# A change to a kernel

A Trainium2 kernel in raw Bass. Each change is traced through the code before it is run; then its result is given, and at the end why.

## The inputs

From the reference program:

~~~python
D_MODEL = 1024
BATCH = 1
SEQ = 256
DEPTH = 1
DA_HEADS = 4
DA_HEAD_DIM = 64
DA_WIDTH = DA_HEADS * 2 * DA_HEAD_DIM
SB_HEADS = 8
SB_HEAD_DIM = 64
SB_WIDTH = SB_HEADS * SB_HEAD_DIM
ROPE_THETA = 10000.0
Q_BLOCK = 128
IN_SIZES = (DA_WIDTH, DA_WIDTH, DA_WIDTH, SB_WIDTH, SB_WIDTH, SB_WIDTH, D_MODEL, D_MODEL)
IN_WIDTH = 3 * DA_WIDTH + 3 * SB_WIDTH + 2 * D_MODEL
N_EXPERTS = 32
TOP_K = 4
D_FF = D_MODEL
SWIGLU_LIMIT = 7.0
SWIGLU_ALPHA = 1.702
MOE_BLOCK = 256
NORM_EPS = 1e-5
kernel_name = "hybrid_diffattn_stickbreak_moe"
_drawn_inputs = setup_inputs
def setup_inputs(seed: int = 0) -> dict:
    key = jax.random.key(seed)
    ks = jax.random.split(key, 24)
    f32 = jnp.float32
    L, D, E, F = DEPTH, D_MODEL, N_EXPERTS, D_FF
    def nrm(k, shape, scale):
        return jax.random.normal(k, shape, f32) * scale
    return {
        "x": nrm(ks[0], (BATCH, SEQ, D), 1.0),
        "norm_mix_g": 1.0 + nrm(ks[1], (L, D), 0.01),
        "w_in": nrm(ks[2], (L, D, IN_WIDTH), D ** -0.5),
        "lambda_q1": nrm(ks[3], (L, DA_HEAD_DIM), 0.1),
        "lambda_k1": nrm(ks[4], (L, DA_HEAD_DIM), 0.1),
        "lambda_q2": nrm(ks[5], (L, DA_HEAD_DIM), 0.1),
        "lambda_k2": nrm(ks[6], (L, DA_HEAD_DIM), 0.1),
        "da_subln_g": 1.0 + nrm(ks[7], (L, 2 * DA_HEAD_DIM), 0.01),
        "w_da_out": nrm(ks[8], (L, DA_WIDTH, D), DA_WIDTH ** -0.5),
        "w_sb_out": nrm(ks[9], (L, SB_WIDTH, D), SB_WIDTH ** -0.5),
        "w_o": nrm(ks[10], (L, D, D), D ** -0.5),
        "norm_ffn_g": 1.0 + nrm(ks[11], (L, D), 0.01),
        "w_router": nrm(ks[12], (L, D, E), D ** -0.5),
        "b_router": nrm(ks[13], (L, E), 0.01),
        "w_gate": nrm(ks[14], (L, E, D, F), D ** -0.5),
        "b_gate": nrm(ks[15], (L, E, F), 0.01),
        "w_up": nrm(ks[16], (L, E, D, F), D ** -0.5),
        "b_up": nrm(ks[17], (L, E, F), 0.01),
        "w_down": nrm(ks[18], (L, E, F, D), F ** -0.5),
        "b_down": nrm(ks[19], (L, E, D), 0.01),
        "norm_final_g": 1.0 + nrm(ks[20], (D,), 0.01),
    }
def setup_inputs(seed=0):
    import zlib
    import numpy as np
    out = dict(_drawn_inputs(seed))
    spreads = {}
    factors = {'lambda_q2': 25.781,
     'da_subln_g': 3.667,
     'b_gate': 21.592,
     'b_up': 31.649,
     'b_down': 51.857,
     'norm_final_g': 200.0,
     'norm_ffn_g': 3.603,
     'b_router': 2.703}
    for name, (base, spread) in spreads.items():
        noise = np.random.default_rng([zlib.crc32(name.encode()), seed]).standard_normal(out[name].shape)
        drawn = base * np.exp(spread * noise) if base else spread * noise
        out[name] = __import__('jax').numpy.asarray(drawn.astype(out[name].dtype))
    for name, factor in factors.items():
        out[name] = (out[name] * factor).astype(out[name].dtype)
    return out
~~~

## The kernel

This version passes the check below. Parts that the changes do not touch are left out, as marked.

~~~python
from contextlib import ExitStack
import numpy as np
import concourse.bass as bass
import concourse.mybir as mybir
from concourse.alu_op_type import AluOpType as ALU
F32 = mybir.dt.float32
BF16 = mybir.dt.bfloat16
I32 = mybir.dt.int32
ACT = mybir.ActivationFunctionType
AX = mybir.AxisListType
P = 128
T = 256
NT = T // P
D = 1024
KC = D // P
HD = 64
HEADS = 8
DA_HEADS = 4
W512 = 512
E = 32
# ... lines 21 to 24 left out
PAIRS = E // 2
PAIRS_PER_ITER = 2
# ... lines 27 to 33 stand in the diff
ROWS2 = 2 * D
FIRST_COLS = T + W512
# ... lines 36 to 41 left out
Q_SCALE = HD ** -0.5
# ... lines 43 to 55 left out
    for at in (1, T + 2):
# ... lines 57 to 67 left out
class Steps:
    def __init__(self, engine, semaphore, base=0):
        self.engine, self.semaphore, self.base, self.n = engine, semaphore, base, 0
    def step(self, instruction):
        instruction.then_inc(self.semaphore, 1)
        self.n += 1
    def settle(self):
# ... lines 75 to 86 stand in the diff
HALVED = 5
def build(nc, x_d, first_d, lam_q1, lam_k1, lam_q2, lam_k2, subln_g, norm_ffn_g, w_router, b_router, b_gate, b_up,
          b_down4, norm_final_g, head_d, experts_d, const_d, out_d):
    ctx = ExitStack()
    with ctx:
        def sb(name, cols, dt=F32):
            return ctx.enter_context(nc.sbuf_tensor(name, [P, cols], dt))
        def sem(name):
            return ctx.enter_context(nc.semaphore(name))
        ring = sb("ring", SLOTS_AT_ALL * SLOT_COLS)
        def whole(s):
            at = SLOT_OF.index(s)
            return ring[:, at * SLOT_COLS:(at + 1) * SLOT_COLS]
        def unit(m):
            return ring[:, 2 * m * SLOT_COLS:2 * (m + 1) * SLOT_COLS]
        def slot(s, rows, cols):
            return whole(s).rearrange("p (c n) -> p c n", c=rows)
# ... lines 104 to 145 left out
        hT = r_a1[:, :].rearrange("p (c t) -> p c t", c=KC)
        mixT = hT
        spare = whole(0)
        b_sum3, b_sum2, b_sum4 = (spare[:, k * D:(k + 1) * D].rearrange("p (c n) -> p c n", c=4) for k in range(3))
# ... lines 150 to 157 stand in the diff
        sga = r_a2[:, :].rearrange("p (c t) -> p c t", c=KC)
        hTr = [r[:, :].rearrange("p (c t) -> p c t", c=KC) for r in (xT_r, g_r)]
        xT = xT_r[:, :].rearrange("p (c s) -> p c s", c=KC)
        kbT = r_kv[:, 0:1024].rearrange("p (c t) -> p c t", c=4)
        vb3 = r_kv[:, 1024:2048].rearrange("p (a n) -> p a n", a=NT)
        gfin = whole(SLOT_OF[0])[:, 0:D]
        xg = whole(SLOT_OF[0])[:, D:2 * D]
        qaT = r_qa[:, 1024:2048].rearrange("p (c t) -> p c t", c=4)
        sgb = r_qa[:, :].rearrange("p (c t) -> p c t", c=KC)
        braw = r_ob[:, 0:2 * BQ].rearrange("p (w n) -> p w n", w=2)
        bpart = [r[:, lo:lo + BQ].bitcast(BF16).rearrange("p (w n) -> p w n", w=2)
# ... lines 169 to 174 stand in the diff
        aT = r_w[:, 4 * BLOCKS:8 * BLOCKS].rearrange("p (h n) -> p h n", h=4)
        pb = r_w[:, 0:HEADS * BLOCKS].rearrange("p (h n) -> p h n", h=HEADS)
# ... lines 177 to 210 left out
        left = carve(r_va, W512 + 72, NT * (E + 4)).rearrange("p (a e) -> p a e", a=NT)
# ... lines 212 to 216 left out
        sq_junk = r_va[:, 0:W512].bitcast(BF16)
        ones_row = sb("ones_row", 2)[:, :]
# ... lines 219 to 224 stand in the diff
        slot_loaded = [sem(f"slot_loaded{s}") for s in range(SLOTS_AT_ALL)]
        unit_loaded = [sem(f"unit_loaded{m}") for m in range(UNITS)]
        third_even = sem("third_even")
        ld_first, last_rows = [sem(f"ld_first{c}") for c in range(KC)], sem("last_rows")
        load_used = sem("load_used")
        early_rows, first_rows_used = sem("early_rows"), sem("first_rows_used")
        early_half = [sem(f"early_half{p}") for p in range(HALVED)]
# ... lines 232 to 234 left out
        ld_bd4, ld_gfin, ld_bias, ld_bias3 = sem("ld_bd4"), sem("ld_gfin"), sem("ld_bias"), sem("ld_bias3")
        ld_gffn = sem("ld_gffn")
        stored = sem("stored")
        const_cast, zeroed = sem("const_cast"), sem("zeroed")
        dve_own, act_own = sem("dve_own"), sem("act_own")
        rstd_ready = sem("rstd_ready")
        squared, summed, sum_spread, rooted, hg_ready, h_ready = (sem(n) for n in (
            "squared", "summed", "sum_spread", "rooted", "hg_ready", "h_ready"))
        lam_dot, lam_exp = sem("lam_dot"), sem("lam_exp")
        step_done = sem("step_done")
# ... lines 245 to 250 stand in the diff
        da_s, da_read, da_nm, da_e, da_w = sem("da_s"), sem("da_read"), sem("da_nm"), sem("da_e"), sem("da_w")
        da_t, da_wt, da_o, da_ssq = sem("da_t"), sem("da_wt"), sem("da_o"), sem("da_ssq")
        da_var, da_std, on_ready, tro, oT_act, oT_dve = (sem(n) for n in (
            "da_var", "da_std", "on_ready", "tro", "oT_act", "oT_dve"))
        yb_done, ya_done, mix_ready, wo_done, x1 = (sem(n) for n in ("yb_done", "ya_done", "mix_ready", "wo_done", "x1"))
        tx_done, hTr_dve, hTr_act, rt_done = (sem(n) for n in ("tx_done", "hTr_dve", "hTr_act", "rt_done"))
# ... lines 257 to 272 left out
        head_v = head_d.rearrange("(u p) n -> u p n", p=P)
        experts_v = experts_d.rearrange("(u p) n -> u p n", p=P)
        def rounds_after_first(engine, body, before=None, resume=None):
# ... lines 276 to 288 left out
        def _(sp_):
# ... lines 290 to 305 left out
            def later_loads():
                sp_.dma_start(br[:, :], b_router[0].partition_broadcast(P)).then_inc(ld_router, 16)
                sp_.dma_start(wr3, w_router.rearrange("(c p) e -> p c e", c=KC)).then_inc(ld_router, 16)
                sp_.wait_ge(bias_parts, 5)
                for k in range(3):
                    for q in range(P // E):
# ... lines 312 to 318 stand in the diff
                    for a in range(NT):
# ... lines 320 to 332 stand in the diff
                sp_.dma_start(whole(SLOT_OF[p]), experts_v[row][:, cols]
                              ).then_inc(unit_loaded[m] if odd else slot_loaded[SLOT_OF[p]], 16)
            def load_columns(row, p, lo, hi, loaded):
                at = (p % 2) * SLOT_COLS
                sp_.dma_start(whole(SLOT_OF[p])[:, lo:hi], experts_v[row][:, at + lo:at + hi]).then_inc(loaded, 16)
# ... lines 338 to 346 left out
            def load_iteration(i, it, opening=False, closing=False):
                for q in range(PAIRS_PER_ITER):
# ... lines 349 to 351 left out
                    for m in range(UNITS):
# ... lines 353 to 362 left out
                        for p in (2 * m, 2 * m + 1):
                            if i is None and p < HALVED:
                                sp_.wait_ge(first_rows_used, p + 1)
                                load_columns(row, p, 0, SLOT_COLS // 2, early_half[p])
                                sp_.wait_ge(load_used, n * LOADS_PER_PAIR + p + 1)
# ... lines 368 to 370 left out
                            sp_.wait_ge(load_used, n * LOADS_PER_PAIR + p + 1)
                            if n == PAIRS - 1 and p == LOADS_PER_PAIR - 1:
# ... lines 373 to 381 stand in the diff
                if SLOT_OF[p] == 10:
                    load_columns(UNITS - 1, LOADS_PER_PAIR - 1, SLOT_COLS // 2, SLOT_COLS, early_rows)
            sp_.wait_ge(*slot_free[SLOT_OF[LOADS_PER_PAIR - 1]])
            load_columns(UNITS - 1, LOADS_PER_PAIR - 1, 0, SLOT_COLS // 2, unit_loaded[UNITS - 1])
            sp_.wait_ge(rt_done, 2)
            sp_.dma_start(bd4, b_down4).then_inc(ld_bd4, 16)
# ... lines 388 to 402 left out
        def _(pool):
# ... lines 404 to 415 left out
            for k in (1, 2):
                own.settle()
                own.step(nc.gpsimd.tensor_tensor(braw, braw, bpart[k - 1], ALU.subtract))
# ... lines 419 to 434 stand in the diff
                pool.wait_ge(y_added, half + 1)
                nc.gpsimd.tensor_tensor(xg[:, cols], x3[:, 0, cols], gfin[:, cols], ALU.mult).then_inc(fin_g, 1)
        @block.scalar
        def _(act):
# ... lines 439 to 450 left out
            nc.scalar.activation(roots, bank(0)[:, 0:T], ACT.Sqrt, scale=1.0 / D, bias=eps).then_inc(rooted, 1)
            act.wait_ge(lam_dot, 2)
            nc.scalar.activation(lam4[:, 2:4], lam4[:, 0:2], ACT.Exp).then_inc(lam_exp, 1)
            def wait_step(i):
                act.wait_ge(step_done, i + 1)
            def pair_banks(i):
# ... lines 457 to 468 stand in the diff
                z = bank(4, 4).rearrange("p (h n) -> p h n", h=4)
                nc.scalar.activation(left_over[:, :, 1:T + 1], z[:, :, 0:T], ACT.Sigmoid, scale=-1.0)
                nc.scalar.activation(left_over[:, :, T + 2:SEG], z[:, :, T:BLOCKS], ACT.Sigmoid,
                                     scale=-1.0).then_inc(sb_f, 1)
                nc.scalar.activation(zb, z[:, :, 0:BLOCKS], ACT.Sigmoid).then_inc(sb_beta, 1)
            def stick_turned(g):
                act.wait_ge(sb_t, g + 1)
                nc.scalar.copy(aT, bank(4, 4).rearrange("p (h n) -> p h n", h=4)[:, :, 0:BLOCKS]).then_inc(sb_aT, 1)
            def stick_out(g):
                act.wait_ge(sb_o, g + 1)
# ... lines 479 to 496 stand in the diff
                    nc.scalar.activation(pb[:, h, 0:T], pb[:, h, 0:T], ACT.Exp, bias=nmx[:, h, 0:1],
                                         accum_out=den[:, h, 0:1])
# ... lines 499 to 505 stand in the diff
                for hd, a in ((hd, a) for hd in heads for a in range(NT)):
                    c0 = (hd % 2) * T + a * P
                    junk = 2 * (hd % 2) + a
                    last = nc.scalar.activation(r_tb[:, junk * P:(junk + 1) * P], bank(6 + hd // 2)[:, c0:c0 + P],
                                                ACT.Square,
                                                accum_out=ossq[:, 2 * hd + a:2 * hd + a + 1])
# ... lines 512 to 519 stand in the diff
                nc.scalar.copy(wT[:, hd % 2, :], bank(4 + hd % 2)[:, 0:BLOCKS]).then_inc(da_wt, 1)
            head_squares((0, 1))
            act.wait_ge(da_ssq, 1)
# ... lines 523 to 528 stand in the diff
            def router_input(a, b):
# ... lines 530 to 598 left out
        def _(dve):
# ... lines 600 to 643 left out
            def wait_step(i):
                dve.wait_ge(step_done, i + 1)
            def pair_banks(i):
                return ps[:, (i % 2) * 2 * W512:((i % 2) * 2 + 2) * W512]
            wait_step(QB)
# ... lines 649 to 723 stand in the diff
                    s = bank(4 + (h + 1) % 4)
# ... lines 725 to 733 left out
            def diff_weights(heads):
                for hd in heads:
                    h1, h2 = 2 * hd, 2 * hd + 1
                    dve.wait_ge(da_e, h2 + 1)
                    own.step(nc.vector.reciprocal(rden[:, h1:h2 + 1, :], den[:, h1:h2 + 1, :]))
                    own.settle()
                    own.step(nc.vector.tensor_scalar(c2[:, hd, :], rden[:, h2, :], lamv[:, 1:2], None, ALU.mult))
                    own.settle()
                    spans = ((0, T), (T, BLOCKS))
                    for a, (lo, hi) in enumerate(spans):
                        own.step(nc.vector.tensor_scalar(pb[:, h2, lo:hi], pb[:, h2, lo:hi], c2[:, hd, a:a + 1], None,
                                                         ALU.mult))
                    own.settle()
                    for a, (lo, hi) in enumerate(spans):
                        last = nc.vector.scalar_tensor_tensor(out=pb[:, h1, lo:hi], in0=pb[:, h1, lo:hi],
# ... lines 749 to 759 stand in the diff
            own.step(nc.vector.reciprocal(orstd, ossq))
            own.settle()
            for hd in range(DA_HEADS):
                for a in range(NT):
                    c0 = (hd % 2) * T + a * P
                    last = nc.vector.tensor_scalar(on3[:, a, hd * P:(hd + 1) * P], bank(6 + hd // 2)[:, c0:c0 + P],
                                                   orstd[:, 2 * hd + a:2 * hd + a + 1], None, ALU.mult)
            last.then_inc(on_ready, 1)
# ... lines 768 to 774 stand in the diff
                                                 r_qa[:, b * W512:(b + 1) * W512], ALU.mult))
            for b in range(4):
                dve.wait_ge(ya_done, b + 1)
# ... lines 778 to 974 left out
            for a in range(NT):
# ... lines 976 to 980 left out
                for half in range(2):
                    cols = slice(half * W512, (half + 1) * W512)
                    nc.vector.scalar_tensor_tensor(out=x3[:, a, cols], in0=x3[:, a, cols], scalar=rstd[:, a:a + 1],
                                                   in1=gfin[:, cols], op0=ALU.mult, op1=ALU.mult).then_inc(fin_done, 1)
        @block.tensor
# ... lines 986 to 1039 stand in the diff
                mm(bank(0)[:, 0:T], ones, sums[0], start=True, stop=True).then_inc(sum_spread, 1)
            def project_first():
# ... lines 1042 to 1049 left out
            def stick_scores(g):
                for hh in (0, 2):
                    pair = [(2 * g + hh // 2, slice(j * HD, (j + 1) * HD), bank(4 + hh + j)) for j in range(2)]
                    for c, rows, z in pair:
                        mm(z[:, 0:T], qbT[rows, c, 0:P], kbT[rows, c, :], start=True, stop=True)
                    for c, rows, z in pair:
                        mm(z[:, T:BLOCKS], qbT[rows, c, P:T], kbT[rows, c, P:T], start=True, stop=True).then_inc(sb_z, 1)
            def stick_turn(g):
                if g == 0:
                    pe.wait_ge(ld_id, 16)
                pe.wait_ge(sb_a, g + 1)
                for hh in range(4):
                    for k in range(3):
                        last = nc.tensor.transpose(bank(4 + hh)[:, k * P:(k + 1) * P], zb[:, hh, k * P:(k + 1) * P], ident)
                last.then_inc(sb_t, 1)
            def stick_values(g):
                pe.wait_ge(sb_aT, g + 1)
                for hh in (0, 2):
                    pair = [(j, 4 * g + j, bank(4)[j % 2 * HD:(j % 2 + 1) * HD, (j // 2) * T:(j // 2 + 1) * T])
                            for j in (hh, hh + 1)]
                    for j, h, o in pair:
                        mm(o, vb3[:, 1, h * HD:(h + 1) * HD], aT[:, j, P:BLOCKS], start=True, stop=False)
                    for j, h, o in pair:
                        last = mm(o[:, 0:P], vb3[:, 0, h * HD:(h + 1) * HD], aT[:, j, 0:P], start=False, stop=True)
                last.then_inc(sb_o, 1)
            pe.wait_ge(zeroed, 1)
# ... lines 1076 to 1095 stand in the diff
                if g == 0:
                    pe.wait_ge(sb_ev, 2)
                else:
                    pe.wait_ge(da_read, 4)
                heads = [(slice(h * (HD // 2), (h + 1) * (HD // 2)), bank(4 + (4 * g + h + 1) % 4)) for h in range(4)]
                for keys, cols, queries in ((slice(0, T), slice(0, T), slice(0, P)),
                                            (slice(P, T), slice(T, BLOCKS), slice(P, T))):
                    for w in range(2):
                        for rows, s in heads:
                            last = mm(s[:, cols], qaT[rows, 2 * g + w, queries], kaT[rows, 2 * g + w, keys],
# ... lines 1106 to 1113 stand in the diff
                    pe.wait_ge(da_wt, hd - 1)
                else:
                    pe.wait_ge(da_read, HEADS)
# ... lines 1117 to 1120 left out
            def first_weights():
                transpose_weights(0)
                transpose_weights(1)
            def head_values(hd):
                pe.wait_ge(da_wt, hd + 1)
                o = bank(6 + hd // 2)[:, (hd % 2) * T:(hd % 2 + 1) * T]
                w = wT[:, hd % 2, :]
                v = va3[:, :, hd * P:(hd + 1) * P]
# ... lines 1129 to 1135 stand in the diff
            head_values(1)
            transpose_weights(3)
# ... lines 1138 to 1145 stand in the diff
                    for a in range(NT):
                        c0 = (hd % 2) * T + a * P
                        last = nc.tensor.transpose(bank(4 + hd // 2)[:, c0:c0 + P], on3[:, a, hd * P:(hd + 1) * P],
# ... lines 1149 to 1155 stand in the diff
                                  heads[:, c, :], start=c == 0, stop=c == 3)
                    if j % 2:
# ... lines 1158 to 1167 left out
            def router_transposes(a, halves):
                for b in halves:
                    for c in range(4):
                        lo = (4 * b + c) * P
# ... lines 1172 to 1178 left out
            def router_transposes_quarter(k):
                pe.wait_ge(x1, 3 + k)
                for c in (2 * k, 2 * k + 1):
                    last = nc.tensor.transpose(bank(7)[:, c * P:(c + 1) * P], x3[:, 1, W512 + c * P:W512 + (c + 1) * P],
# ... lines 1183 to 1189 stand in the diff
                    last = mm(bank(half), mixT[:, j, 0:P], out_weights(j, half), start=j == 0, stop=j == KC - 1)
            last.then_inc(wo_done, 1)
# ... lines 1192 to 1273 left out
            def expert_iteration(i, it, opening=False, closing=False):
                for q in range(PAIRS_PER_ITER):
# ... lines 1276 to 1278 left out
                    def loaded(m):
                        s = SLOT_OF[m]
                        if opening and q == 1 and m < HALVED:
                            pe.wait_ge(early_half[m], 16)
# ... lines 1283 to 1289 stand in the diff
                        else:
                            if m == 0:
# ... lines 1292 to 1403 left out
    for n, step in enumerate(STEP_OF_SLOT):
        c0 = STEP_COLS[step]
        if step in (QA, KA):
# ... lines 1407 to 1411 left out
    for half in range(2):
# ... lines 1413 to 1454 left out
~~~

## The check

Each version is built for the chip and then run in the instruction-level simulator with its race detector on. The run must end, and the outputs must be finite and agree with the reference within bounds. A version can fail by a data race, a semaphore race, a deadlock, NaN or inf, wrong values, a read of memory that it has not written, or a refusal by the build. The simulator fills memory that was never written with NaN and refuses most reads of bytes that still belong to an earlier tile. The race detector takes semaphore waits and drains, with what follows from them, as order. Queue order serves between TensorE's matmuls and transposes, except in the row-tile case below; on another engine it does not order a compute instruction's write after an earlier compute instruction's read, whatever the distance. It also counts as data races, when nothing orders them, two engines on one PSUM bank and 32-partition quadrant, reads included; two matmuls from different row tiles of one tiling mode into one bank and quadrant; and two Pool instructions in which different Q7 cores both read or both write the same 16 partitions, the cores being counted from each operand's start partition. A wait on an engine's compute instruction covers its earlier compute instructions. Most reads of SBUF or PSUM bytes last written under another tensor's name are refused, padding included.

## Change 1, to the kernel above

~~~diff
--- before.py
+++ after.py
@@ -27,7 +27,6 @@
 ITERS = PAIRS // PAIRS_PER_ITER
 SLOTS_AT_ALL = 12
 SLOT_COLS = 4096
-HEAD_RING = 8
 HEAD_LOADS = 14
 LOADS_PER_PAIR = 12
 LOADS_PER_ITER = PAIRS_PER_ITER * LOADS_PER_PAIR
@@ -75,12 +74,20 @@
         self.engine.wait_ge(self.semaphore, self.base + self.n)
 QB, KB, VB, QA, KA, VA, GA0, GA1, GB0, GB1 = range(10)
 STEP_OF_SLOT = [QB, KB, VB, QA, KA, VA, GA0, GA1, GB0, GB1]
-STEP_SLOT = {QB: 0, KB: 1, VB: 2, QA: 3, KA: 4, VA: 5, GA0: 6, GA1: 7, GB0: 8, GB1: 9}
+HEAD_SLOT = {1: 1, 2: 2, 3: 3, 4: 4, 5: 5, 6: 6, 7: 7, 8: 1, 9: 2, 10: 3, 11: 5, 12: 4, 13: 6}
+HEAD_BEFORE = {8: KB, 9: VB, 10: QA, 11: VA, 12: KA, 13: GA0}
+HEAD_ORDER = (1, 2, 3, 5, 6, 7, 4, 8, 9, 10, 12, 11, 13)
+SEVEN = [VB, QA, KA, VA, GA0, GA1, GB0, GB1]
+def head_turn(n):
+    return 2 if n in HEAD_BEFORE else 1
+def seven_banks(k):
+    b = 2 * (k % 2)
+    return (b, 0), (b + 1, 0), (b, T)
 STEP_COLS = {QA: 0, KA: 512, VA: 1024, QB: 1536, KB: 2048, VB: 2560, GA0: 3072, GA1: 3584, GB0: 4096, GB1: 4608}
 DVE_STEPS_PER_ITER = 6
 SC_PER_PAIR = 4
 SC_AHEAD = SC_PER_PAIR - 1
-SLOT_OF = [6, 7, 0, 8, 1, 9, 2, 3, 10, 4, 5, 11]
+SLOT_OF = [7, 1, 8, 0, 2, 9, 3, 5, 10, 4, 6, 11]
 assert sorted(SLOT_OF) == list(range(SLOTS_AT_ALL))
 UNITS = LOADS_PER_PAIR // 2
 START_FILL = 8
@@ -150,8 +157,9 @@
         a_sum1, a_sum2 = (spare[:, 3 * D + k * W512:3 * D + (k + 1) * W512].rearrange("p (c t) -> p c t", c=4)
                           for k in range(2))
         a_sum3, a_sum4 = (r_o[:, k * W512:(k + 1) * W512].rearrange("p (c t) -> p c t", c=4) for k in range(2))
-        def blocks_of(w):
-            return [[w[:, 4 * i:4 * i + 4, j * T:(j + 1) * T] for j in range(2)] for i in range(2)]
+        def blocks_of(i):
+            w = slot(HEAD_SLOT[i], KC, W512)
+            return [[w[:, 4 * a:4 * a + 4, b * T:(b + 1) * T] for b in range(2)] for a in range(2)]
         g_s = o_s = g_r[:, :]
         u_s = sg_s = r_va[:, :]
         qbT = r_a2[:, 0:1024].rearrange("p (c t) -> p c t", c=4)
@@ -169,6 +177,12 @@
                  for r, lo in ((r_tb, 0), (r_wt, 0), (r_wt, BQ))]
         kaT = r_ka[:, :].rearrange("p (c t) -> p c t", c=4)
         va3 = r_va[:, :].rearrange("p (a n) -> p a n", a=NT)
+        step_out = {VB: vb3, VA: va3, QA: qaT, KA: kaT, GA0: sga[:, 0:4, :], GA1: sga[:, 4:8, :], GB0: sgb[:, 0:4, :],
+                    GB1: sgb[:, 4:8, :]}
+        def result(i, tokens, features):
+            if i in (VB, VA):
+                return step_out[i][:, tokens, features * T:(features + 1) * T].rearrange("p (f t) -> p f t", f=2)
+            return step_out[i][:, 2 * features:2 * features + 2, tokens * P:(tokens + 1) * P]
         hTm = r_va[:, :].rearrange("p (c s) -> p c s", c=KC)
         zb = r_w[:, 0:4 * BLOCKS].rearrange("p (h n) -> p h n", h=4)
         left_over = r_w[:, 4 * BLOCKS:4 * (BLOCKS + SEG)].rearrange("p (h n) -> p h n", h=4)
@@ -219,6 +233,9 @@
         ps = ctx.enter_context(nc.psum_tensor("ps", [P, 8 * W512], F32))
         def bank(b, n=1):
             return ps[:, b * W512:(b + n) * W512]
+        def seven_bank(k, g):
+            b, lo = seven_banks(k)[g]
+            return bank(b)[:, lo:lo + T].rearrange("p (f t) -> p f t", f=2)
         def pair_bank(q):
             return 2 * (q % 2)
         Y_B = 4
@@ -245,6 +262,7 @@
         a_sums, b_sums, seven_done, seven_first, seven_read = (sem(n) for n in (
             "a_sums", "b_sums", "seven_done", "seven_first", "seven_read"))
         evac = [sem(f"evac{i}") for i in range(10)]
+        gate_ready = sem("gate_ready")
         rope_done = sem("rope_done")
         sb_z, sb_gap, sb_f, sb_beta, sb_a, sb_t, sb_aT, sb_o, sb_ev = (sem(n) for n in (
             "sb_z", "sb_gap", "sb_f", "sb_beta", "sb_a", "sb_t", "sb_aT", "sb_o", "sb_ev"))
@@ -312,7 +330,7 @@
                         sp_.dma_start(bias3[k * E:(k + 1) * E, :, q * BQ:(q + 1) * BQ],
                                       bpart[k][q:P:P // E, :, :]).then_inc(ld_bias3, 16)
             load_first()
-            for n in (1, 2, 3, 5, 6, 7, 4, 9, 10, 11, 12, 8, 13):
+            for n in HEAD_ORDER:
                 if n == 2:
                     small_loads()
                 if n == 7:
@@ -320,13 +338,11 @@
                         sp_.dma_start(x3[:, a, :], x_d[a * P:(a + 1) * P, :]).then_inc(ld_x[a], 16)
                 if n == 4:
                     sp_.wait_ge(step_done, QB + 1)
-                if n == HEAD_RING + 1:
+                if n == 8:
                     later_loads()
-                if n == HEAD_RING:
-                    sp_.wait_ge(step_done, VA + 1)
-                if n > HEAD_RING:
-                    sp_.wait_ge(step_done, STEP_OF_SLOT[n - HEAD_RING] + 1)
-                sp_.dma_start(whole(n % HEAD_RING), head_v[n - 1]).then_inc(slot_loaded[n % HEAD_RING], 16)
+                if n in HEAD_BEFORE:
+                    sp_.wait_ge(step_done, HEAD_BEFORE[n] + 1)
+                sp_.dma_start(whole(HEAD_SLOT[n]), head_v[n - 1]).then_inc(slot_loaded[HEAD_SLOT[n]], 16)
             def load_half(row, p):
                 m, odd = divmod(p, 2)
                 cols = slice(odd * SLOT_COLS, (odd + 1) * SLOT_COLS)
@@ -373,9 +389,9 @@
                                 load_last(row)
                             else:
                                 load_half(row, p)
-            slot_free = {6: (step_done, GA0 + 1), 7: (step_done, GA1 + 1), 8: (da_read, HEADS), 9: (tro, 1),
-                         0: (step_done, GB0 + 1), 1: (step_done, GB1 + 1), 2: (yb_done, 4), 3: (ya_done, 4),
-                         10: (mix_ready, 4), 4: (wo_done, 2), 5: (wo_done, 4), 11: (wo_done, 4)}
+            slot_free = {7: (step_done, GA1 + 1), 1: (step_done, GB0 + 1), 8: (da_read, HEADS), 0: (step_done, GB1 + 1),
+                         2: (step_done, GB1 + 1), 9: (tro, 1), 3: (yb_done, 4), 5: (ya_done, 4),
+                         10: (mix_ready, 4), 4: (wo_done, 2), 6: (wo_done, 4), 11: (wo_done, 4)}
             for p in range(LOADS_PER_PAIR - 1):
                 sp_.wait_ge(*slot_free[SLOT_OF[p]])
                 load_half(p // 2, p)
@@ -419,16 +435,6 @@
                 own.settle()
                 own.step(nc.gpsimd.tensor_copy(bpart[k], braw))
             assert own.n == 5
-            pool.wait_ge(step_done, VB + 1)
-            pool.wait_ge(slot_loaded[STEP_SLOT[VA]], 16)
-            (b11, b12), (b21, b22) = blocks_of(slot(STEP_SLOT[VA], KC, W512))
-            nc.gpsimd.tensor_tensor(b_sum3, b22, b12, ALU.subtract).then_inc(b_sums, 1)
-            pool.wait_ge(b_sums, 5)
-            nc.gpsimd.tensor_tensor(b12, b12, b11, ALU.subtract).then_inc(b_sums, 1)
-            pool.wait_ge(b_sums, 6)
-            nc.gpsimd.tensor_tensor(b_sum2, b22, b12, ALU.subtract).then_inc(b_sums, 1)
-            pool.wait_ge(b_sums, 7)
-            nc.gpsimd.tensor_tensor(b_sum4, b21, b_sum2, ALU.subtract).then_inc(b_sums, 1)
             pool.wait_ge(ld_gfin, 16)
             for half in range(2):
                 cols = slice(half * W512, (half + 1) * W512)
@@ -457,12 +463,14 @@
                 return ps[:, (i % 2) * 2 * W512:((i % 2) * 2 + 2) * W512]
             wait_step(KB)
             nc.scalar.copy(r_kv[:, 0:1024], pair_banks(KB)).then_inc(evac[KB], 1)
-            def seven_copies(k, i, dst, g1):
+            def seven_first_copy(k):
                 act.wait_ge(seven_done, 6 * k + 1)
-                nc.scalar.copy(dst[:, 1, 0:T], bank(g1)[:, 0:T]).then_inc(seven_first, 1)
+                nc.scalar.copy(result(SEVEN[k], 1, 0), seven_bank(k, 0)).then_inc(seven_first, 1)
+            def seven_copies(k):
+                seven_first_copy(k)
                 act.wait_ge(seven_done, 6 * k + 3)
-                nc.scalar.copy(dst[:, 0, 0:T], bank(g1)[:, 0:T]).then_inc(evac[i], 1)
-            seven_copies(0, VB, vb3, 0)
+                nc.scalar.copy(result(SEVEN[k], 0, 0), seven_bank(k, 0)).then_inc(evac[SEVEN[k]], 1)
+            seven_copies(0)
             def stick_shares(g):
                 act.wait_ge(sb_z, 4 * (g + 1))
                 act.wait_ge(sb_gap, g + 1)
@@ -479,18 +487,22 @@
                 act.wait_ge(bias_parts, 5)
                 nc.scalar.copy(obT[:, 2 * g:2 * g + 2, :], bank(4).rearrange("p (c t) -> p c t", c=2)).then_inc(sb_ev, 1)
             stick_shares(0)
+            seven_copies(1)
             stick_turned(0)
+            seven_copies(2)
             stick_out(0)
-            seven_copies(1, VA, va3, 2)
+            seven_copies(3)
             stick_shares(1)
-            def sigmoid_of(i, dst, half):
-                wait_step(i)
-                nc.scalar.activation(dst[:, 4 * half:4 * half + 4, :], pair_banks(i).rearrange("p (c t) -> p c t", c=4),
-                                     ACT.Sigmoid).then_inc(evac[i], 1)
-            sigmoid_of(GA0, sga, 0)
+            def sigmoid_of(i):
+                act.wait_ge(evac[i], 2)
+                nc.scalar.activation(step_out[i], step_out[i], ACT.Sigmoid).then_inc(gate_ready, 1)
+            seven_copies(4)
+            seven_copies(5)
+            sigmoid_of(GA0)
             stick_turned(1)
-            sigmoid_of(GA1, sga, 1)
             stick_out(1)
+            seven_copies(6)
+            sigmoid_of(GA1)
             def diff_exp(heads):
                 for h in heads:
                     act.wait_ge(da_nm, h + 1)
@@ -499,7 +511,7 @@
                     nc.scalar.activation(pb[:, h, T:BLOCKS], pb[:, h, T:BLOCKS], ACT.Exp, bias=nmx[:, h, 1:2],
                                          accum_out=den[:, h, 1:2]).then_inc(da_e, 1)
             diff_exp(range(0, 4))
-            sigmoid_of(GB0, sgb, 0)
+            seven_copies(7)
             diff_exp(range(4, 8))
             def head_squares(heads):
                 act.wait_ge(da_o, heads[-1] + 1)
@@ -512,8 +524,6 @@
                 last.then_inc(da_ssq, 1)
             act.wait_ge(ld_bias3, 16 * 12)
             for hd in range(DA_HEADS):
-                if hd == 2:
-                    sigmoid_of(GB1, sgb, 1)
                 act.wait_ge(da_t, hd + 1)
                 if hd >= 2:
                     act.wait_ge(da_o, hd - 1)
@@ -523,6 +533,8 @@
             head_squares((2, 3))
             act.wait_ge(da_var, 1)
             nc.scalar.activation(ossq, ossq, ACT.Sqrt).then_inc(da_std, 1)
+            sigmoid_of(GB0)
+            sigmoid_of(GB1)
             act.wait_ge(tro, 1)
             nc.scalar.activation(oT[:, 0:2, :], bank(4).rearrange("p (c t) -> p c t", c=2), ACT.Copy,
                                  scale=g_sub8).then_inc(oT_act, 1)
@@ -649,75 +661,139 @@
             nc.vector.scalar_tensor_tensor(out=qbT, in0=bank(4, 4).rearrange("p (j n) -> p j n", j=4)[:, :, 0:T],
                                            scalar=Q_SCALE, in1=inv_rms.unsqueeze(1).to_broadcast([P, 4, T]),
                                            op0=ALU.mult, op1=ALU.mult).then_inc(evac[QB], 1)
-            dve.wait_ge(slot_loaded[STEP_SLOT[VB]], 16)
-            (b11, b12), (b21, b22) = blocks_of(slot(STEP_SLOT[VB], KC, W512))
-            nc.vector.tensor_tensor(b_sum3, b22, b12, ALU.subtract).then_inc(b_sums, 1)
-            dve.wait_ge(b_sums, 1)
-            nc.vector.tensor_tensor(b12, b12, b11, ALU.subtract).then_inc(b_sums, 1)
-            dve.wait_ge(b_sums, 2)
-            nc.vector.tensor_tensor(b_sum2, b22, b12, ALU.subtract).then_inc(b_sums, 1)
-            dve.wait_ge(b_sums, 3)
-            nc.vector.tensor_tensor(b_sum4, b21, b_sum2, ALU.subtract).then_inc(b_sums, 1)
-            def seven_adds(k, i, dst, g2, g3):
-                left, right = slice(0, T), slice(T, 2 * T)
+            def block_sums(k):
+                i = SEVEN[k]
+                (b11, b12), (b21, b22) = blocks_of(i)
+                dve.wait_ge(slot_loaded[HEAD_SLOT[i]], 16 * head_turn(i))
+                nc.vector.tensor_tensor(b12, b12, b11, ALU.subtract).then_inc(b_sums, 1)
+                if k:
+                    dve.wait_ge(seven_done, 6 * k - 4)
+                dve.wait_ge(b_sums, 4 * k + 1)
+                nc.vector.tensor_tensor(b_sum2, b22, b12, ALU.subtract).then_inc(b_sums, 1)
+            def later_sums(k):
+                (b11, b12), (b21, b22) = blocks_of(SEVEN[k])
+                if k:
+                    dve.wait_ge(seven_done, 6 * k)
+                dve.wait_ge(b_sums, 4 * k + 2)
+                nc.vector.tensor_tensor(b_sum3, b_sum2, b11, ALU.subtract).then_inc(b_sums, 1)
+                nc.vector.tensor_tensor(b_sum4, b21, b_sum2, ALU.subtract).then_inc(b_sums, 1)
+            def add_second(k):
+                i = SEVEN[k]
                 dve.wait_ge(seven_first, k + 1)
-                for at, b, onto, into in ((2, g2, dst[:, 1, left], dst[:, 0, right]),
-                                          (4, g2, dst[:, 1, left], dst[:, 1, right]),
-                                          (5, g3, dst[:, 1, right], dst[:, 1, right]),
-                                          (6, g2, dst[:, 1, left], dst[:, 1, left]),
-                                          (7, g3, dst[:, 0, right], dst[:, 0, right])):
-                    if at < 7:
-                        dve.wait_ge(seven_done, 6 * k + at)
-                    else:
-                        wait_step(i)
-                    if at == 5:
-                        dve.wait_ge(seven_read, 5 * k + 2)
-                    nc.vector.tensor_tensor(into, bank(b)[:, 0:T], onto, ALU.add).then_inc(seven_read, 1)
+                dve.wait_ge(seven_done, 6 * k + 2)
+                nc.vector.tensor_tensor(result(i, 0, 1), seven_bank(k, 1), result(i, 1, 0), ALU.add).then_inc(seven_read, 1)
+            def add_fourth(k):
+                i = SEVEN[k]
+                dve.wait_ge(seven_done, 6 * k + 4)
+                nc.vector.tensor_tensor(result(i, 1, 1), seven_bank(k, 1), result(i, 1, 0), ALU.add).then_inc(seven_read, 1)
+            def add_fifth(k):
+                i = SEVEN[k]
+                dve.wait_ge(seven_done, 6 * k + 5)
+                dve.wait_ge(seven_read, 5 * k + 2)
+                nc.vector.tensor_tensor(result(i, 1, 1), seven_bank(k, 2), result(i, 1, 1), ALU.add).then_inc(seven_read, 1)
+            def add_sixth(k):
+                i = SEVEN[k]
+                dve.wait_ge(seven_done, 6 * k + 6)
+                nc.vector.tensor_tensor(result(i, 1, 0), seven_bank(k, 1), result(i, 1, 0), ALU.add).then_inc(seven_read, 1)
+            def add_last(k):
+                i = SEVEN[k]
+                wait_step(i)
+                nc.vector.tensor_tensor(result(i, 0, 1), seven_bank(k, 2), result(i, 0, 1), ALU.add).then_inc(seven_read, 1)
                 dve.wait_ge(seven_read, 5 * k + 5)
                 nc.vector.engine_nop().then_inc(evac[i], 1)
-            seven_adds(0, VB, vb3, 1, 2)
+            block_sums(0)
+            later_sums(0)
+            add_second(0)
+            block_sums(1)
+            add_fourth(0)
+            add_fifth(0)
+            add_sixth(0)
+            later_sums(1)
+            add_last(0)
             dve.wait_ge(ld_const, 16 * 3)
             dve.wait_ge(const_cast, 1)
-            def stick_weights(g):
+            def stick_gaps(g):
                 if g:
                     dve.wait_ge(sb_o, g)
                 own.settle()
                 nc.vector.memset(left_over[:, :, 0:1], 0.0)
                 nc.vector.memset(left_over[:, :, T + 1:T + 2], 0.0).then_inc(sb_gap, 1)
+            def stick_scan(g, heads):
                 dve.wait_ge(sb_gap, g + 1)
                 dve.wait_ge(sb_f, g + 1)
-                for hh in range(4):
+                for hh in heads:
                     own.step(nc.vector.tensor_tensor_scan(left_over[:, hh, 1:SEG], left_over[:, hh, 1:SEG],
                                                           seed[:, 1:SEG], 0.0, ALU.mult, ALU.add))
+            def stick_weights(g):
                 own.settle()
                 dve.wait_ge(sb_beta, g + 1)
                 nc.vector.tensor_tensor(zb[:, :, 0:T], zb[:, :, 0:T], left_over[:, :, 0:T], ALU.mult)
                 nc.vector.tensor_tensor(zb[:, :, T:BLOCKS], zb[:, :, T:BLOCKS], left_over[:, :, T + 1:SEG - 1],
                                         ALU.mult).then_inc(sb_a, 1)
-            def rotate(i, dst, scale):
-                wait_step(i)
-                x4 = pair_banks(i).rearrange("p (g w t) -> p g w t", g=2, w=2)
+            def rotate(i, scale):
+                dst = step_out[i]
+                dve.wait_ge(evac[i], 2)
+                x4 = dst.rearrange("p (g w) t -> p g w t", g=2)
                 turned = r_tb.rearrange("p (g w t) -> p g w t", g=2, w=2)
                 cos, sin = rope_t[:, 0:T], rope_t[:, T:2 * T]
                 own.settle()
-                nc.vector.scalar_tensor_tensor(out=dst, in0=pair_banks(i).rearrange("p (c t) -> p c t", c=4),
-                                               scalar=scale, in1=cos.unsqueeze(1).to_broadcast([P, 4, T]),
-                                               op0=ALU.mult, op1=ALU.mult)
                 for w in range(2):
-                    last = nc.vector.scalar_tensor_tensor(out=turned[:, :, w, :], in0=x4[:, :, 1 - w, :],
-                                                          scalar=(-scale, scale)[w],
-                                                          in1=sin.unsqueeze(1).to_broadcast([P, 2, T]), op0=ALU.mult,
-                                                          op1=ALU.mult)
-                last.then_inc(evac[i], 1)
-                dve.wait_ge(evac[i], 1)
+                    own.step(nc.vector.scalar_tensor_tensor(out=turned[:, :, w, :], in0=x4[:, :, 1 - w, :],
+                                                            scalar=(-scale, scale)[w],
+                                                            in1=sin.unsqueeze(1).to_broadcast([P, 2, T]), op0=ALU.mult,
+                                                            op1=ALU.mult))
+                own.settle()
+                own.step(nc.vector.scalar_tensor_tensor(out=dst, in0=dst, scalar=scale,
+                                                        in1=cos.unsqueeze(1).to_broadcast([P, 4, T]), op0=ALU.mult,
+                                                        op1=ALU.mult))
+                own.settle()
                 own.step(nc.vector.tensor_tensor(dst, dst, r_tb.rearrange("p (c t) -> p c t", c=4), ALU.add))
                 nc.vector.engine_nop().then_inc(rope_done, 1)
+            stick_gaps(0)
+            add_second(1)
+            stick_scan(0, range(4))
+            add_fourth(1)
+            add_fifth(1)
             stick_weights(0)
+            block_sums(2)
+            add_sixth(1)
+            add_last(1)
+            later_sums(2)
+            add_second(2)
+            block_sums(3)
+            add_fourth(2)
+            add_fifth(2)
+            add_sixth(2)
+            later_sums(3)
+            add_last(2)
             dve.wait_ge(ld_bias3, 16 * 12)
-            rotate(QA, qaT, Q_SCALE)
-            rotate(KA, kaT, 1.0)
-            seven_adds(1, VA, va3, 3, 0)
+            rotate(QA, Q_SCALE)
+            add_second(3)
+            block_sums(4)
+            add_fourth(3)
+            add_fifth(3)
+            stick_gaps(1)
+            add_sixth(3)
+            later_sums(4)
+            add_last(3)
+            rotate(KA, 1.0)
+            add_second(4)
+            block_sums(5)
+            add_fourth(4)
+            add_fifth(4)
+            stick_scan(1, range(2))
+            add_sixth(4)
+            later_sums(5)
+            add_last(4)
+            stick_scan(1, range(2, 4))
+            add_second(5)
             stick_weights(1)
+            add_fourth(5)
+            add_fifth(5)
+            block_sums(6)
+            add_sixth(5)
+            later_sums(6)
+            add_last(5)
             def diff_max(heads):
                 for h in heads:
                     dve.wait_ge(da_s, h + 1)
@@ -749,11 +825,24 @@
                                                               scalar=rden[:, h1, a:a + 1], in1=pb[:, h2, lo:hi],
                                                               op0=ALU.mult, op1=ALU.add)
                     last.then_inc(da_w, 1)
-            dve.wait_ge(sb_o, 2)
+            add_second(6)
             diff_max(range(0, 4))
-            diff_weights((0, 1))
+            add_fourth(6)
+            block_sums(7)
+            add_fifth(6)
+            diff_weights((0,))
+            add_sixth(6)
+            later_sums(7)
+            add_last(6)
             diff_max(range(4, 8))
-            diff_weights((2, 3))
+            add_second(7)
+            diff_weights((1,))
+            add_fourth(7)
+            diff_weights((2,))
+            add_fifth(7)
+            add_sixth(7)
+            diff_weights((3,))
+            add_last(7)
             dve.wait_ge(da_ssq, 2)
             nc.vector.tensor_scalar(ossq, ossq, 1.0 / P, NORM_EPS, ALU.mult, ALU.add).then_inc(da_var, 1)
             dve.wait_ge(da_std, 1)
@@ -768,7 +857,7 @@
             dve.wait_ge(tro, 1)
             nc.vector.tensor_scalar(oT[:, 2:4, :], bank(5).rearrange("p (c t) -> p c t", c=2), g_sub8, None,
                                     ALU.mult).then_inc(oT_dve, 1)
-            dve.wait_ge(evac[GB1], 1)
+            dve.wait_ge(gate_ready, 4)
             for b in range(4):
                 dve.wait_ge(yb_done, b + 1)
                 own.step(nc.vector.tensor_tensor(r_qa[:, b * W512:(b + 1) * W512], bank(b),
@@ -986,54 +1075,58 @@
         def _(pe):
             mm = nc.tensor.matmul
             def wait_slot(n):
-                pe.wait_ge(slot_loaded[n % HEAD_RING], 16 * (n // HEAD_RING + (1 if n % HEAD_RING else 0)))
-            def project(i, halfway=None):
-                n = STEP_SLOT[i]
-                wait_slot(n)
-                if i in (QA, GA0):
-                    pe.wait_ge(evac[i - 1], 2)
-                if i >= 2:
-                    pe.wait_ge(evac[i - 2], 2 if i - 2 in (VB, VA) else 1)
-                w = slot(n % HEAD_RING, KC, W512)
-                b = (i % 2) * 2
+                pe.wait_ge(slot_loaded[HEAD_SLOT[n]], 16 * head_turn(n))
+            def project_keys():
+                wait_slot(KB)
+                w = slot(HEAD_SLOT[KB], KC, W512)
                 for j in range(4):
-                    if halfway and j == 2:
-                        halfway()
                     for c in range(KC):
-                        if i == KB and j == 0 and c % 4 == 0:
+                        if j == 0 and c % 4 == 0:
                             pe.wait_ge(h_ready, c // 4 + 1)
-                        wj, h = w[:, c, j * P:(j + 1) * P], hT[:, c, :]
-                        last = mm(bank(b + j // 2)[:, (j % 2) * T:(j % 2 + 1) * T], wj, h, start=c == 0,
-                                  stop=c == KC - 1)
+                        last = mm(bank(2 + j // 2)[:, (j % 2) * T:(j % 2 + 1) * T], w[:, c, j * P:(j + 1) * P],
+                                  hT[:, c, :], start=c == 0, stop=c == KC - 1)
                 last.then_inc(step_done, 1)
-            def project_by_seven(k, i):
-                n = STEP_SLOT[i]
-                wait_slot(n)
-                g1, g2, g3 = (bank(b)[:, 0:T] for b in ((0, 1, 2), (2, 3, 0))[k])
-                (b11, b_sum1), (b21, b22) = blocks_of(slot(n, KC, W512))
+            def project(k, after_first=None, after_fourth=None, after_sixth=None):
+                i = SEVEN[k]
+                wait_slot(i)
+                (b11, b_sum1), (b21, b22) = blocks_of(i)
                 a11, a12, a21, a22 = (hT[:, 4 * c:4 * c + 4, a * P:(a + 1) * P] for a in range(NT) for c in range(2))
-                def product(out, a, b, start):
-                    for c in range(4):
-                        last = mm(out, a[:, c, :], b[:, c, :], start=start and c == 0, stop=c == 3,
-                                  skip_group_check=True)
+                def product(g, a, b, start):
+                    if i in (VB, VA):
+                        for c in range(4):
+                            last = mm(seven_bank(k, g).rearrange("p f t -> p (f t)"), a[:, c, :], b[:, c, :],
+                                      start=start and c == 0, stop=c == 3, skip_group_check=True)
+                        return last
+                    for f in range(2):
+                        for c in range(4):
+                            last = mm(seven_bank(k, g)[:, f, :], b[:, c, f * P:(f + 1) * P], a[:, c, :],
+                                      start=start and c == 0, stop=c == 3, skip_group_check=True)
                     return last
-                if k:
-                    pe.wait_ge(evac[i - 2], 1)
-                product(g1, a11, b11, True).then_inc(seven_done, 1)
+                if k == 1:
+                    pe.wait_ge(evac[KB], 1)
+                if k >= 2:
+                    pe.wait_ge(evac[SEVEN[k - 2]], 2)
+                product(0, a11, b11, True).then_inc(seven_done, 1)
                 pe.wait_ge(a_sums, 1)
+                pe.wait_ge(b_sums, 4 * k + 2)
+                product(1, a_sum2, b_sum2, True).then_inc(seven_done, 1)
+                if after_first:
+                    after_first()
+                pe.wait_ge(seven_first, k + 1)
+                product(0, a12, b21, False).then_inc(seven_done, 1)
+                pe.wait_ge(seven_read, 5 * k + 1)
                 pe.wait_ge(b_sums, 4 * k + 3)
-                product(g2, a_sum2, b_sum2, True).then_inc(seven_done, 1)
-                pe.wait_ge(seven_first, k + 1)
-                product(g1, a12, b21, False).then_inc(seven_done, 1)
-                pe.wait_ge(seven_read, 5 * k + 1)
-                product(g2, a_sum3, b_sum3, False).then_inc(seven_done, 1)
-                pe.wait_ge(evac[i - 1], 1)
-                product(g3, a_sum1, b_sum1, True).then_inc(seven_done, 1)
+                product(1, a_sum3, b_sum3, False).then_inc(seven_done, 1)
+                if after_fourth:
+                    after_fourth()
+                product(2, a_sum1, b_sum1, True).then_inc(seven_done, 1)
                 pe.wait_ge(seven_read, 5 * k + 2)
                 pe.wait_ge(b_sums, 4 * k + 4)
-                product(g2, a22, b_sum4, False).then_inc(seven_done, 1)
+                product(1, a22, b_sum4, False).then_inc(seven_done, 1)
+                if after_sixth:
+                    after_sixth()
                 pe.wait_ge(seven_read, 5 * k + 3)
-                product(g3, a_sum4, b22, False).then_inc(step_done, 1)
+                product(2, a_sum4, b22, False).then_inc(step_done, 1)
             def spread_sum():
                 pe.wait_ge(zeroed, 1)
                 pe.wait_ge(summed, 1)
@@ -1076,20 +1169,20 @@
             for _ in range(START_FILL):
                 mm(bank(1)[:, 0:P], ones, ones, start=True, stop=True)
             project_first()
-            project(KB)
-            project_by_seven(0, VB)
+            project_keys()
+            project(0)
             pe.wait_ge(evac[KB], 1)
             stick_scores(0)
-            project(QA)
+            project(1)
             stick_turn(0)
-            project(KA)
+            project(2)
             stick_values(0)
-            project_by_seven(1, VA)
-            pe.wait_ge(sb_ev, 1)
-            stick_scores(1)
-            project(GA0)
-            stick_turn(1)
-            project(GA1)
+            def second_scores():
+                pe.wait_ge(sb_ev, 1)
+                stick_scores(1)
+            project(3, after_fourth=second_scores)
+            project(4)
+            project(5, after_fourth=lambda: stick_turn(1))
             stick_values(1)
             pe.wait_ge(rope_done, 2)
             def diff_scores(g):
@@ -1106,8 +1199,7 @@
                                       start=w == 0, stop=w == 1)
                             if cols.start and w == 1:
                                 last.then_inc(da_s, 1)
-            project(GB0, halfway=lambda: diff_scores(0))
-            diff_scores(1)
+            project(6, after_first=lambda: diff_scores(0), after_sixth=lambda: diff_scores(1))
             def transpose_weights(hd):
                 pe.wait_ge(da_w, hd + 1)
                 if hd >= 2:
@@ -1129,7 +1221,7 @@
                 mm(o[:, 0:P], w[:, 0:P], v[:, 0], start=True, stop=False)
                 mm(o[:, 0:P], w[:, P:T], v[:, 1], start=False, stop=True)
                 mm(o[:, P:T], w[:, T:BLOCKS], v[:, 1], start=True, stop=True).then_inc(da_o, 1)
-            project(GB1, halfway=first_weights)
+            project(7, after_fourth=first_weights)
             pe.wait_ge(evac[VA], 2)
             head_values(0)
             transpose_weights(2)
@@ -1138,8 +1230,8 @@
             head_values(2)
             head_values(3)
             wait_slot(10)
-            pe.wait_ge(evac[GB0], 1)
-            pe.wait_ge(evac[GB1], 1)
+            pe.wait_ge(evac[GB0], 2)
+            pe.wait_ge(evac[GB1], 2)
             def transpose_outputs():
                 pe.wait_ge(on_ready, 1)
                 for hd in range(DA_HEADS):
@@ -1149,7 +1241,7 @@
                                                    ident)
                 last.then_inc(tro, 1)
             def project_out(n, first_bank, heads, done):
-                w = slot(n % HEAD_RING, 4, D)
+                w = slot(HEAD_SLOT[n], 4, D)
                 for j in range(KC):
                     for c in range(4):
                         last = mm(bank(first_bank + j // 2)[:, (j % 2) * T:(j % 2 + 1) * T], w[:, c, j * P:(j + 1) * P],
@@ -1183,7 +1275,7 @@
                                                ident)
                 last.then_inc(tx_done, 1)
             def out_weights(j, half):
-                return slot((12 + half) % HEAD_RING, KC, W512)[:, j, :]
+                return slot(HEAD_SLOT[12 + half], KC, W512)[:, j, :]
             for j in range(KC):
                 pe.wait_ge(mix_ready, j // 2 + 1)
                 for half in range(2):
@@ -1283,7 +1375,7 @@
                         if first_pair and m == LOADS_PER_PAIR - 1:
                             pe.wait_ge(early_rows, 16)
                         if m % 2 == 0 and (opening or closing):
-                            before = len(range(s or HEAD_RING, HEAD_LOADS, HEAD_RING)) if s < HEAD_RING else 0
+                            before = list(HEAD_SLOT.values()).count(s)
                             pe.wait_ge(slot_loaded[s], (before + (1 if opening else 3) + q) * 16)
                         elif last_pair and m == LOADS_PER_PAIR - 1:
                             pe.wait_ge(last_rows, 16)
~~~

### Trace

1. Hunks in order.
   - Constants: `HEAD_RING` goes; `HEAD_SLOT`, `HEAD_BEFORE`, `HEAD_ORDER`, `SEVEN`, `seven_banks` and a new `SLOT_OF` arrive.
   - `blocks_of(i)` takes a step; `step_out`, `result` and `seven_bank` are views.
   - `gate_ready` is a new semaphore.
   - SP: load order and `slot_free`.
   - Pool: the VA block sums go.
   - ACT: `seven_copies` for k = 0..7, with in-place sigmoids.
   - DVE: `block_sums`, `later_sums`, `add_*`; `rotate` reads SBUF.
   - PE: `project(k)` does seven products for all eight steps, with hooks.
   - Later uses of slots and `evac` are renumbered.

2. Bank map. `seven_banks(k)` returns `(b, 0), (b + 1, 0), (b, T)` with b = 0 for even k and 2 for odd. For k=0, group 0 is bank 0 columns 0..255, group 1 is bank 1 columns 0..255, and group 2 is bank 0 columns 256..511. Groups 0 and 2 now share a bank; the removed code had `(0, 1, 2)` and `(2, 3, 0)`, so three different banks.

3. `block_sums` arithmetic. `b12` becomes b12-b11, `b_sum2` is b22-b12+b11, `b_sum3 = b_sum2 - b11` is b22-b12, and `b_sum4` is b21-`b_sum2`. These are the same four values as the removed formulas. Each k gives four increments, so the PE waits of 4k+2, 4k+3 and 4k+4 name the right ones.

4. Is `b_sum2` overwritten while product 2 reads it? `block_sums(k)` waits `seven_done` 6k-4; for k=1 that is 2, the count after product 2 of k=0. `later_sums(1)` waits 6, after product 6 of k=0, the reader of `b_sum4`. The wait on `b_sums` 4k+1 also orders the new `b_sum2` write after `later_sums(k-1)`'s reads. No overlap remains.

5. Slots. VB uses slot 2 turn 1, GB1 slot 2 turn 2. Load 9 waits `step_done` VB+1, which product 7 raises after all block reads. KA (slot 4) is reloaded by 12 after KA+1. Slot 0 keeps `spare` until GB1 via `slot_free`. PE and DVE both wait `16 * head_turn`. `SLOT_OF` is a permutation of 0..11. The counts agree.

6. Waits at k=0 on the PE, instruction by instruction. Product 1 into bank 0 raises `seven_done` to 1. Product 2 into bank 1 raises it to 2. `pe.wait_ge(seven_first, k + 1)` holds product 3 until ACT's first copy is done; it goes into bank 0 and raises 3. `seven_read` 1 and `b_sums` 3 come next, then product 4 into bank 1 (4). `after_fourth` is None. Then `product(2, a_sum1, b_sum1, True)` writes bank 0, columns 256..511, with no wait in front.

7. Who else is on bank 0 then? ACT: `act.wait_ge(seven_done, 6 * k + 3)` followed by `nc.scalar.copy(result(SEVEN[k], 0, 0), seven_bank(k, 0))`, which reads bank 0 columns 0..255 on all 128 partitions and then increments `evac[VB]`. Does the PE wait for that increment before product 5? The waits between product 3 and product 5 are `seven_read` >= 1 and `b_sums` >= 3. The first comes from `add_second(0)`, which follows `seven_first` 1, that is ACT's first copy, not its second. The second is from `later_sums(0)`, with no ACT wait. The old `pe.wait_ge(evac[i - 1], 1)` went, and nothing for `evac[i]` replaced it. ACT's read and the PE's write on bank 0 are unordered.

8. Do disjoint columns excuse it? No: the Trainium skill's page on PSUM says the partial-sum banks must be guarded by bank and 32-partition quadrant, disjoint columns included, and reads against another engine's accesses collide too. The check counts the same.

9. The same copy against DVE. `add_fifth(0)` reads `seven_bank(0, 2)` in bank 0 after `seven_done` 5 and `seven_read` 2. Neither is tied to `evac[VB]`, so an ACT read and a DVE read of bank 0 are unordered as well. Middle trip k=3: `second_scores` waits `sb_ev` 1, but `stick_out(0)` precedes `seven_copies(3)` on ACT, so it does not cover the copy. Last trip k=7: `first_weights` waits `da_w` 2 through `diff_weights((1,))`, whose `da_e` comes from `diff_exp(range(0, 4))`, before `seven_copies(7)`. `da_read` is a DVE matter too. The gap is therefore in the plain k=0 trip and in later ones.

10. The other bank pairings. Product 7 into bank b waits `seven_read` 5k+3, after `add_fifth`. Product 6 into b+1 waits 5k+2, after `add_fourth`. Product 4 waits 5k+1. The next use of the pair waits `evac[SEVEN[k - 2]]` 2, which needs both ACT's copy and DVE's last add. Those are ordered; only the second ACT copy is not.

11. Accumulation bits for feature-major steps, k=1 (QA). `product` loops f = 0, 1 with `start=start and c == 0`. Both f blocks lie in bank 2, columns 0..127 and 128..255. The f=1 start clears the written bits of the whole bank on all quadrants, by the same page, so f=0's bits are clear. Product 3 then runs with `start=False`; its first matmul on f=0 overwrites a11·b11 instead of adding. The same happens in group 1 (products 2, 4, 6: the adds of the partial are taken from each stage) and group 2 (5 and 7). `skip_group_check=True` keeps the simulator's group check silent. VB and VA issue one start per 256-column product and are sound. This gives wrong values from QA on.

12. Deadlock. k=1: `stick_gaps(0)` precedes `add_second(1)` on DVE, and ACT passes `stick_shares(0)` before `seven_copies(1)`. k=3: `sb_o` 1 is met before `stick_gaps(1)`. k=5: `stick_weights(1)` needs `sb_f` 2 and follows `add_second(5)`, before the PE's `stick_turn(1)`. k=6: `diff_scores(1)` sits after product 6, and `add_sixth(6)` and `diff_max(4..7)` follow. k=7: `diff_weights((0,))` and `((1,))` precede `first_weights`. Each wait has its producer earlier; no cycle shows.

13. `rotate` now reads `dst` in place. Both sine halves `own.step`, then `own.settle()` precedes the overwrite, and another settle precedes the add. The ACT sigmoid waits `evac[i]` 2. Later multiplications wait `gate_ready` 4. These are ordered.

14. Weighing. Two faults stand. The unordered accesses to bank 0 (ACT's second copy against PE product 5, and DVE's `add_fifth`) arise in the first trip, VB, on every schedule as far as the semaphores order it. The lost partial sums begin one step later, at QA, and show only in the final comparison. The forecast is a data race on a PSUM bank, with wrong values behind it.

Verdict before the run: it fails with a data race (chance of passing: 4 in 100).

### Result

The version failed with a data race.

~~~text
PsumBankConflict: PSUM bank conflict (core 0): Activation READ(ps) and the earlier PE WRITE(ps) both use PSUM bank 0, partitions 0-31, and nothing orders them: the earlier instruction is PE instruction #93 and engine Activation is only synchronized with PE instructions through #85.
Prior Instruction I-2090 :  PE Matmult out=[dt.float32@ps_set+256:[[4096, 128], [1, 256]]] in=[dt.float32@ring_set+18176:[[49152, 128], [1, 256]], dt.float32@ring_set+15744:[[49152, 128], [1, 128]]] start_tensor_calc=False stop_tensor_calc=True tile_size=(128, 128) tile_position=(0, 0)  update:S[seven_done]++1
Current Instruction I-606 : ACT TensorCopy wait:S[seven_done]>=3 out=[dt.float32@ring_set+9216:[[49152, 128], [1, 256]]] in=[dt.float32@ps_set:[[4096, 128], [1, 256]]]  update:S[evac2]++1
~~~

## Trying a fix

Step 7 found it: I-606 is ACT's second copy, I-2090 (#93) ends product 5 in bank 0, and #85 ends product 3. Product 5 needs `evac[i]` >= 1, after the hook. Step 11's second start, which clears the first half's bits, is mended too.

~~~diff
--- before.py
+++ after.py
@@ -1101,5 +1101,5 @@
                         for c in range(4):
                             last = mm(seven_bank(k, g)[:, f, :], b[:, c, f * P:(f + 1) * P], a[:, c, :],
-                                      start=start and c == 0, stop=c == 3, skip_group_check=True)
+                                      start=start and f == 0 and c == 0, stop=c == 3, skip_group_check=True)
                     return last
                 if k == 1:
@@ -1120,4 +1120,5 @@
                 if after_fourth:
                     after_fourth()
+                pe.wait_ge(evac[i], 1)
                 product(2, a_sum1, b_sum1, True).then_inc(seven_done, 1)
                 pe.wait_ge(seven_read, 5 * k + 2)
~~~

The wait orders ACT's copy before product 5 and, through `seven_done`, before `add_fifth`. DVE's increment of `evac[i]` follows `step_done`, so it comes after the wait. ACT needs only product 3 for that copy, so no cycle appears. One start clears the bank; the second half then overwrites first and adds later. The remaining risk lies in left-out slot and alias lines, which the race may have hidden. Chance of passing: 80 in 100.

The patched version passed the check.

With both edits the check finds no race, and the outputs agree with the reference within its bounds; the version was not run on a chip. Neither edit was tested alone. The wait cures the race at every k and also orders `add_fifth` behind the copy. It gives up the overlap of product 5 with ACT's second copy. The banks stay packed as the change set out. Putting group 2 into a bank of the other pair, as the removed code did, would instead need an order against that pair's readers, which `pe.wait_ge(evac[i - 1], 1)` gave there.

## Why change 1 failed

The rule is printed in the check and on the skill's PSUM page: two engines on one bank and quadrant need an order, disjoint columns included. Before the change, the groups took banks `(0, 1, 2)` and `(2, 3, 0)`, so for VB product 5 did not enter the bank that ACT's second copy was reading.

By that page, overlap on a chip raises `PSUM_COLLISION` and mostly returns wrong read data, so a chip is at risk too (not run).

The trace in hindsight. The forecast of a data race was right. Step 7 decided it: it lists the waits between products 3 and 5 and finds none that ACT's second copy raises. Step 9's `add_fifth` against the copy at k = 0, and product 5's missing wait at later k, follow from the code but were not reported by the run. At k = 7 `add_fifth` was already behind the copy, because `diff_weights((2,))` comes before it on DVE and waits for a `da_e` that ACT raises after `seven_copies(7)`. Step 11's second fault follows from the skill's zero region, though no run showed it alone. The patched version lacks both. Its pass bears out steps 4, 5, 12 and 13 in the simulator; the patch adds one wait, which closes no cycle.

To carry over. When a change packs two accumulation groups into one PSUM bank, list for each new access every other engine's pending read or write of that bank in the same quadrants, and find a wait that covers it, on its own increment or on that of a later compute instruction or drain of its engine, directly or through other waits. In the same change, check that each further start flag does not clear the written bits of a group still open there.
